# A change to a kernel

A Trainium2 kernel in Tile. Each change is traced through the code before it is run; then its result is given, and at the end why.

## The inputs

From the reference program:

~~~python
D_MODEL = 1024
BATCH = 1
SEQ = 2048
DEPTH = 2
GRID_W = 64
CTX_LEN = 256
ROPE_THETA = 10000.0
Q_BLOCK = 128
EPS = 1e-6
A_HEADS = 8
A_NOPE = 64
A_ROPE = 32
A_V = 64
A_Q_RANK = 384
A_KV_RANK = 256
A_WIDTH = A_HEADS * A_V
A_SCALE = (A_NOPE + A_ROPE) ** -0.5
B_HEADS = 8
B_KV_HEADS = 2
B_GROUP = B_HEADS // B_KV_HEADS
B_HD = 64
B_WIDTH = B_HEADS * B_HD
B_SCALE = B_HD ** -0.5
EVEN_WIDTH = A_WIDTH + B_WIDTH
EVEN_SPLITS = [A_Q_RANK, A_KV_RANK, A_ROPE, A_WIDTH,
               B_HEADS * B_HD, B_KV_HEADS * B_HD, B_KV_HEADS * B_HD, B_WIDTH]
EVEN_IN = sum(EVEN_SPLITS)
C_CHUNK = 128
C_GROUPS = 8
C_WIDTH = 1024
C_GROUP_W = C_WIDTH // C_GROUPS
ODD_IN = 3 * C_WIDTH
N_EVEN = (DEPTH + 1) // 2
N_ODD = DEPTH // 2
DEEPNORM_ALPHA = (2 * DEPTH) ** 0.25
DEEPNORM_BETA = (8 * DEPTH) ** -0.25
kernel_name = 'hybrid_mla_gqa_gmlp_prefix_dit'
_drawn_inputs = setup_inputs
def setup_inputs(seed: int = 0) -> dict:
    key = jax.random.key(seed)
    ks = iter(jax.random.split(key, 32))
    D = D_MODEL
    def nrm(shape, scale):
        return jax.random.normal(next(ks), shape, jnp.float32) * scale
    def gain(shape):
        return 1.0 + nrm(shape, 0.05)
    return {
        'x': nrm((BATCH, SEQ, D), 1.0),
        'c': nrm((BATCH, D), 1.0),
        'ctx': nrm((BATCH, CTX_LEN, D), 1.0),
        'c_ctx': nrm((D,), 1.0),
        'e_w_mod': nrm((N_EVEN, D, 3 * D), D ** -0.5),
        'e_b_mod': nrm((N_EVEN, 3 * D), 0.02),
        'e_w_in': nrm((N_EVEN, D, EVEN_IN), D ** -0.5),
        'e_a_q_norm': gain((N_EVEN, A_Q_RANK)),
        'e_a_kv_norm': gain((N_EVEN, A_KV_RANK)),
        'e_a_w_uq': nrm((N_EVEN, A_Q_RANK, A_HEADS * (A_NOPE + A_ROPE)), A_Q_RANK ** -0.5),
        'e_a_w_ukv': nrm((N_EVEN, A_KV_RANK, A_HEADS * (A_NOPE + A_V)), A_KV_RANK ** -0.5),
        'e_b_q_norm': gain((N_EVEN, B_HD)),
        'e_b_k_norm': gain((N_EVEN, B_HD)),
        'e_w_out': nrm((N_EVEN, EVEN_WIDTH, D), EVEN_WIDTH ** -0.5 * DEEPNORM_BETA),
        'e_ln_g': gain((N_EVEN, D)),
        'e_ln_b': nrm((N_EVEN, D), 0.02),
        'o_w_mod': nrm((N_ODD, D, 3 * D), D ** -0.5),
        'o_b_mod': nrm((N_ODD, 3 * D), 0.02),
        'o_w_in': nrm((N_ODD, D, ODD_IN), D ** -0.5),
        'o_v_ln_g': gain((N_ODD, C_WIDTH)),
        'o_v_ln_b': nrm((N_ODD, C_WIDTH), 0.02),
        'o_w_s': nrm((N_ODD, C_GROUPS, C_CHUNK, C_CHUNK), C_CHUNK ** -0.5),
        'o_b_s': 1.0 + nrm((N_ODD, C_GROUPS, C_CHUNK), 0.02),
        'o_w_out': nrm((N_ODD, C_WIDTH, D), C_WIDTH ** -0.5 * DEEPNORM_BETA),
        'o_ln_g': gain((N_ODD, D)),
        'o_ln_b': nrm((N_ODD, D), 0.02),
    }
def setup_inputs(seed=0):
    import zlib
    import numpy as np
    out = dict(_drawn_inputs(seed))
    spreads = {}
    factors = {'ctx': 8.0,
     'c_ctx': 4.175,
     'e_b_mod': 8.0,
     'e_a_q_norm': 8.0,
     'e_a_kv_norm': 8.0,
     'e_a_w_uq': 5.875,
     'e_b_q_norm': 8.0,
     'e_b_k_norm': 8.0,
     'e_ln_b': 2.789,
     'o_b_mod': 5.175,
     'o_v_ln_g': 7.101,
     'o_v_ln_b': 8.0,
     'o_b_s': 8.0,
     'o_ln_b': 2.811}
    for name, (base, spread) in spreads.items():
        noise = np.random.default_rng([zlib.crc32(name.encode()), seed]).standard_normal(out[name].shape)
        drawn = base * np.exp(spread * noise) if base else spread * noise
        out[name] = __import__('jax').numpy.asarray(drawn.astype(out[name].dtype))
    for name, factor in factors.items():
        out[name] = (out[name] * factor).astype(out[name].dtype)
    return out
~~~

## The kernel

This version passes the check below. Parts that the changes do not touch are left out, as marked.

~~~python
# ... lines 1 to 3 stand in the diff
import concourse.bacc as bacc
import concourse.bass as bass
import concourse.tile as tile
from concourse import mybir
from concourse.bass_utils import run_bass_kernel_spmd
F32 = mybir.dt.float32
F32R = mybir.dt.float32r
AF = mybir.ActivationFunctionType
ALU = mybir.AluOpType
AX = mybir.AxisListType
PSUM = bass.MemoryType.PSUM
P = 128
D = 1024
NK = D // P
SEQ = 2048
CTX = 256
NT = SEQ + CTX
NTT = NT // P
CH = 512
EPS = 1e-6
NH = 8
QR, KVR = 384, 256
NOPE, ROPE, DV = 64, 32, 64
HD = 64
SA = (NOPE + ROPE) ** -0.5
SB = HD ** -0.5
ALPHA = 4 ** 0.25
SHUF_B = [(j + 16) % 32 for j in range(32)]
SHUF_A = [(j // 16) * 16 + (j + 8) % 16 for j in range(32)]
class Env:
    pass
def consts(e):
    nc, I = e.nc, e.ins
    g = e.glob
    e.ident = g.tile([P, P], F32, name="ident")
    nc.sync.dma_start(e.ident, I["ident"])
    e.ones = g.tile([P, P], F32, name="ones")
    nc.vector.memset(e.ones, 1.0)
# ... lines 42 to 50 stand in the diff
    with tc.tile_pool(name="p1c", bufs=1) as cp, tc.tile_pool(name="p1", bufs=2, reuse_waits="tile") as sp, \
            tc.tile_pool(name="p1ps", bufs=1, space=PSUM, reuse_waits="tile") as pp:
        ap = early.enter_context(tc.tile_pool(name="p1a", bufs=2, side="right", reuse_waits="tile"))
        sc = cp.tile([P, NK, 2], F32, name="sc")
        nc.sync.dma_start(sc, I["cc"])
        nc.scalar.activation(sc, sc, AF.Silu)
        bmod = cp.tile([P, 16], F32, name="bmod")
        nc.sync.dma_start(bmod, I["bmod"])
# ... lines 59 to 68 stand in the diff
            src = I["ctxT"] if c < 0 else I["xT"][:, c * CH:(c + 1) * CH]
            src = src.rearrange("(k p) t -> p k t", p=P)
            r = sp.tile([P, 2, CH], F32, name="xr", tag=tag, bufs=bufs)
            nc.sync.dma_start(r[:, :, :CTX if c < 0 else CH], src[:, 2 * kk:2 * kk + 2, :])
            return r
        ring = [("wr", 2), ("wh", 3), ("wl", 3), ("wh", 3), ("wl", 3), ("wh", 3), ("wl", 3), ("wr", 2)]
        mps = pp.tile([P, 16, 2], F32, name="mps", tag="misc", bufs=2)
        for j in range(4):
            ps = pp.tile([P, CH], F32, name="ps", tag="ps", bufs=4)
            for kk in range(4):
                tag, bufs = ring[(4 * j + kk) % 8]
                w = sp.tile([P, 2, CH], F32, name="wr", tag=tag, bufs=bufs)
                nc.sync.dma_start(w, I["e_w_mod"].rearrange("(k p) f -> p k f", p=P)[:, 2 * kk:2 * kk + 2, j * CH:(j + 1) * CH])
                for k in range(2):
                    nc.tensor.matmul(ps[:2, :], lhsT=sc[:, 2 * kk + k, :], rhs=w[:, k, :],
                                     start=kk + k == 0, stop=kk + k == 4)
            mrow = ap.tile([2, CH], F32, name="mrow", tag="sq", bufs=4)
            nc.scalar.activation(mrow, ps[:2, :], AF.Copy)
            for i in range(4):
                nc.tensor.transpose(mps[:, 4 * j + i, :], mrow[:, i * P:(i + 1) * P], e.ident[:2, :2])
            if j == 2:
                raw = {(c, kk): raws(c, kk, "xl", 9) for c in (-1, 0) for kk in range(4)}
        md = cp.tile([P, 2, 16], F32, name="md")
# ... lines 92 to 98 stand in the diff
                n *= s
            nc.sync.dma_start(w[:, :n], src)
            h = sp.tile([P, 1024], F32R, name="wh", tag="wh", bufs=3)
            l = sp.tile([P, 1024], F32R, name="wl", tag="wl", bufs=3)
            nc.gpsimd.tensor_scalar(out=h[:, :n], in0=w[:, :n], scalar1=1.0, scalar2=0.0, op0=ALU.mult, op1=ALU.add)
            nc.vector.tensor_tensor(out=l[:, :n], in0=w[:, :n], in1=h[:, :n].bitcast(F32), op=ALU.subtract)
            if len(shape) == 3:
                return tuple(t[:, :n].rearrange("p (a b) -> p a b", a=shape[1]) for t in (h, l))
            return tuple(t[:, :n].rearrange("p (a b c) -> p a b c", a=shape[1], b=shape[2]) for t in (h, l))
        def acts(c):
            n = CTX if c < 0 else CH
            pool, bufs = (ap, 4) if c < 0 else (sp, 9)
            tag = "xc" if c < 0 else "x"
            ci = 1 if c < 0 else 0
            H, L = [], []
            for kk in range(4):
                r = raw[c, kk] if (c, kk) in raw else raws(c, kk)
                h = pool.tile([P, 2, n], F32R, name="xh", tag=tag + "h", bufs=bufs)
                l = pool.tile([P, 2, n], F32R, name="xl", tag=tag + "l", bufs=bufs)
                for k in range(2 * kk, 2 * kk + 2):
                    nc.scalar.activation(r[:, k % 2, :n], r[:, k % 2, :n], AF.Identity, scale=md[:, ci, 8 + k:9 + k],
                                         bias=md[:, ci, k:k + 1])
                nc.gpsimd.tensor_scalar(out=h, in0=r[:, :, :n], scalar1=1.0, scalar2=0.0, op0=ALU.mult, op1=ALU.add)
                nc.vector.tensor_tensor(out=l, in0=r[:, :, :n], in1=h.bitcast(F32), op=ALU.subtract)
                H += [h[:, k, :] for k in range(2)]
                L += [l[:, k, :] for k in range(2)]
            return H, L, n
        def mm3(out, wh, wl, xh, xl, ks):
            n = len(ks)
            for i, k in enumerate(ks):
                nc.tensor.matmul(out, lhsT=wh(k), rhs=xh(k), start=i == 0, stop=False)
                nc.tensor.matmul(out, lhsT=wh(k), rhs=xl(k), start=False, stop=False)
                nc.tensor.matmul(out, lhsT=wl(k), rhs=xh(k), start=False, stop=i == n - 1)
        def gemm(w, x, m=P):
            h, l, n = x
# ... lines 134 to 140 stand in the diff
            m, n = y.shape
            o = sp.tile([P, 2, CH], F32R, name="oo", tag="oo", bufs=3)[:m, :, :n]
            split(e, o[:, 0, :], o[:, 1, :], y)
            nc.sync.dma_start(dst.rearrange("s p t -> p s t"), o.bitcast(F32))
        def rope(t, c, tab, mask):
            m, n = t.shape
            C, S = tab[c]
            s = tmp(m, n, "sq", 4)
            nc.vector.stream_shuffle(s, t, mask=mask)
            nc.gpsimd.tensor_tensor(out=t, in0=t, in1=C[:m], op=ALU.mult)
            nc.vector.tensor_tensor(out=s, in0=s, in1=S[:m], op=ALU.mult)
            nc.vector.tensor_tensor(out=t, in0=t, in1=s, op=ALU.add)
        def tables(name, chunks):
            r = {}
            for c in chunks:
                C = ap.tile([P, CH], F32, name="tc", tag="tc", bufs=2)
                S = ap.tile([P, CH], F32, name="ts", tag="ts", bufs=2)
                nc.sync.dma_start(C, I["cos" + name][:, c * CH:(c + 1) * CH])
# ... lines 159 to 187 stand in the diff
                n = ps.shape[1]
# ... lines 189 to 199 stand in the diff
                n = ps.shape[1]
                a = n // P
                t = tmp(P, n, "t", 6)
                nc.scalar.activation(t, ps, AF.Copy)
                pt = pp.tile([P, CH], F32, name="pt", tag="misc", bufs=2)
                for i in range(a):
                    nc.tensor.transpose(pt[:, i * P:(i + 1) * P], t[:, i * P:(i + 1) * P], e.ident)
                vt = ap.tile([P, 4, 2, 2, DV], F32R, name="vt", tag="vt", bufs=3)
                src = pt.rearrange("p (a g d) -> p a g d", a=4, g=2)[:, :a]
                split(e, vt[:, :a, :, 0, :], vt[:, :a, :, 1, :], src)
# ... lines 210 to 215 stand in the diff
                    ps = gemm(w, X[c])
# ... lines 217 to 224 stand in the diff
            ts, sqs, C2 = {}, {}, {}
            for j in range(2):
                w = weights(I["w1"][6 + j], [P, NK, P])
                for c in xs:
                    ps = gemm(w, X[c])
                    n = ps.shape[1]
                    sq, t = tmp(P, n, "sq", 4), tmp(P, n, "t", 6)
                    nc.scalar.activation(sq, ps, AF.Square)
                    nc.scalar.activation(t, ps, AF.Copy, scale=gkv[:, j:j + 1])
                    ts[c, j] = t
                    if j == 0:
# ... lines 236 to 258 stand in the diff
                for j in range(4):
                    ps = pp.tile([P, CH], F32, name="ps", tag="ps", bufs=4)[:, :n]
# ... lines 261 to 266 stand in the diff
                for a in range(n // P):
                    ps = pp.tile([P, CH], F32, name="ps", tag="ps", bufs=4)
                    mm3(ps, lambda k: C2[c, k][0][:, a * P:(a + 1) * P], lambda k: C2[c, k][1][:, a * P:(a + 1) * P],
                        lambda k: wv[0][:, k, :], lambda k: wv[1][:, k, :], range(2))
                    vt = ap.tile([P, NH, 2, DV], F32R, name="va", tag="vt", bufs=3)
# ... lines 272 to 277 stand in the diff
                for c in qs:
                    ps = gemm(w, X[c])
                    sq, t = tmp(P, CH, "sq", 4), tmp(P, CH, "t", 6)
                    nc.scalar.activation(sq, ps, AF.Square)
                    nc.scalar.activation(t, ps, AF.Copy, scale=gq[:, j:j + 1])
                    if j == 0:
                        sqs[c] = sq
                    else:
# ... lines 286 to 305 stand in the diff
                    query_norms()
                for i in range(2):
                    for c in qs:
                        cs = slice(c * CH, (c + 1) * CH)
                        ps = pp.tile([P, CH], F32, name="ps", tag="ps", bufs=4)
                        mm3(ps, lambda k: w[0][:, i, k, :], lambda k: w[1][:, i, k, :],
                            lambda k: C3[c, k][0], lambda k: C3[c, k][1], range(3))
                        if s < 2:
                            j = 2 * s + i
                            put(ps, e.QN[:, j * P:(j + 1) * P, cs])
                        else:
                            t = tmp(P, CH, "t", 6)
# ... lines 318 to 351 stand in the diff
        g += [e.kp.tile([P, 2, CH], F32R, name="q", tag="q", bufs=2) for u in range(2)]
    else:
        g += [e.carry.tile([P, 4, CH], F32R, name="xc", tag="xc", bufs=1)]
    r, i = Ring(), 0
    r.groups = []
    for t in g:
        n = t.shape[1] // 2
        r.groups.append((i, n, t.rearrange("p (k s) t -> p k s t", s=2)))
        r += [(t[:, 2 * k, :], t[:, 2 * k + 1, :]) for k in range(n)]
        i += n
    return r
class Ring(list):
    pass
def z_load(e, b, group, queue=None):
    i, n, t = group
    cs = slice(b * CH, (b + 1) * CH)
    q = queue or e.nc.sync
    t = t.bitcast(F32)
    q.dma_start(t[:, :, 1, :], e.O[i * P:(i + n) * P, cs].rearrange("(k p) t -> p k t", p=P))
    for u in range(2):
        r = e.R1[2 * i:2 * (i + n), cs].rearrange("(k u) t -> u k t", u=2)[u]
        q.dma_start(t[u * DV:(u + 1) * DV, :, 0, :], r.partition_broadcast(DV))
# ... lines 374 to 386 stand in the diff
    K = e.kp.tile([P, 2, NT], F32R, name="k", tag="k", bufs=2)
    V = e.kp.tile([P, NTT, P], F32R, name="v", tag="v", bufs=2)
    if h < NH:
        load(e, K[:NOPE], e.KA[:, h * NOPE:(h + 1) * NOPE, :].rearrange("s p t -> p s t"))
        load(e, K[NOPE:NOPE + ROPE], e.KR.rearrange("s p t -> p s t"))
        load(e, V, e.VA[h])
    else:
        g = (h - NH) // 4
        for u in range(2):
            load(e, K[u * HD:(u + 1) * HD], e.KB[:, g * HD:(g + 1) * HD, :].rearrange("s p t -> p s t"))
        load(e, V, e.VB[g])
    return [K[:, i, :] for i in range(2)], V
def queries(e, h, g):
    cs = slice(g * CH, (g + 1) * CH)
# ... lines 401 to 410 left out
def attention(e):
    nc, tc = e.nc, e.tc
    SC, EC = 768, 768
    LAG, LEAD, EGAP = 3, 6, 2.25
    with tc.tile_pool(name="atc", bufs=1, reuse_waits="tile") as cp, \
            tc.tile_pool(name="at", bufs=2, reuse_waits="tile") as sp, \
            tc.tile_pool(name="atps", bufs=1, space=PSUM, reuse_waits="tile") as pp:
        e.sums = cp.tile([P, SEQ // P, 2 * NH], F32, name="sums")
        e.parts = cp.tile([P, SEQ // P, 2 * NH, 3], F32, name="parts")
        NG = SEQ // CH
        work = [(h, g) for h in range(2 * NH) for g in range(NG)]
        kv, qs, prs, stats, pts = {}, {}, {}, {}, {}
        acc, gates = {}, {}
        kv[0], qs[0] = e.first
        def score(n, c):
# ... lines 426 to 436 left out
            js = slice(j * P, (j + 1) * P)
# ... lines 438 to 450 left out
            if c == 2:
                nc.vector.tensor_reduce(out=stats[n][:, 3:4], in_=stats[n][:, 0:3], axis=AX.X, op=ALU.max, negate=True)
        def expo(n, c):
            i, j = divmod(n, 4)
            h, g = work[i]
            x = prs[n][:, c * EC:(c + 1) * EC]
            nc.scalar.activation(x, x, AF.Exp, bias=stats[n][:, 3:4], accum_out=e.parts[:, 4 * g + j, h, c:c + 1])
        def turn(s):
            i, t = divmod(s, NTT)
            pt = pp.tile([P, CH], F32, name="pt", tag="pt", bufs=3)
            for j in range(4):
                nc.tensor.transpose(pt[:, j * P:(j + 1) * P], prs[4 * i + j][:, t * P:(t + 1) * P], e.ident)
            ph = sp.tile([P, CH], F32R, name="ph", tag="ph", bufs=LAG + 2)
            pl = sp.tile([P, CH], F32R, name="pl", tag="pl", bufs=LAG + 2)
# ... lines 465 to 472 stand in the diff
        def mul(s):
            i, t = divmod(s, NTT)
            h, g = work[i]
            if t == 0:
                gates[i] = sp.tile([P, CH], F32, name="gt", tag="gt", bufs=2)
                nc.sync.dma_start(gates[i][:DV], e.G[h * DV:(h + 1) * DV, g * CH:(g + 1) * CH])
                acc[i] = pp.tile([P, CH], F32, name="o", tag="o", bufs=1)
            for u, p in enumerate(pts.pop(s)):
                nc.tensor.matmul(acc[i], lhsT=kv[h][1][:, t, :], rhs=p, start=t + u == 0, stop=t + u == NTT)
            if t == NTT - 1:
                ob = sp.tile([P, CH], F32, name="ob", tag="ob", bufs=2)
                o = acc.pop(i)
                nc.scalar.activation(ob[:DV], o[DV:], AF.Copy)
                nc.vector.tensor_tensor(out=ob[:DV], in0=o[:DV], in1=ob[:DV], op=ALU.add)
                (nc.vector if i >= len(work) - NG else nc.gpsimd).tensor_tensor(out=ob[:DV], in0=ob[:DV], in1=gates.pop(i)[:DV], op=ALU.mult)
                (nc.scalar if i == len(work) - 1 else nc.sync).dma_start(e.O[h * DV:(h + 1) * DV, g * CH:(g + 1) * CH], ob[:DV])
        def recip(b):
            qs = slice(4 * b, 4 * b + 4)
            nc.vector.tensor_reduce(out=e.sums[:, qs, :], in_=e.parts[:, qs], axis=AX.X, op=ALU.add)
            nc.vector.reciprocal(e.sums[:, qs, :], e.sums[:, qs, :])
            rp = pp.tile([P, CH], F32, name="rp", tag="pt", bufs=3)
# ... lines 494 to 497 left out
            cs = slice(b * CH, (b + 1) * CH)
# ... lines 499 to 518 left out
        for k in range(NK):
            units.append((end - (NG - 1) * NTT + 4 * k + 12, 5, lambda k: z_split(e, e.Z[0][k], sp.tile([P, CH], F32, name="zt", tag="zt", bufs=2), True), k))
        for u in sorted(units, key=lambda u: u[:2]):
            u[2](*u[3:])
def phase3(e):
    nc, tc, I = e.nc, e.tc, e.ins
    NB = SEQ // CH
    with tc.tile_pool(name="p3", bufs=2, reuse_waits="tile") as sp, \
            tc.tile_pool(name="p3c", bufs=1, reuse_waits="tile") as cp, \
            tc.tile_pool(name="p3ps", bufs=1, space=PSUM, reuse_waits="tile") as pp:
        def row(src, name):
            t = cp.tile([P, D], F32, name=name)
            nc.sync.dma_start(t, src.partition_broadcast(P))
            return t
        def column(src, name):
            t = cp.tile([P, NK], F32, name=name)
# ... lines 535 to 542 stand in the diff
                nc.gpsimd.tensor_scalar(out=C[n], in0=C[n], scalar1=ALPHA, scalar2=0.0, op0=ALU.mult, op1=ALU.add)
            mg, mb = column(I["rows"][0], "mg"), column(I["rows"][1], "mb")
            sh, s1 = column(e.M[1], "sh"), column(e.M[2], "s1")
            nc.vector.tensor_scalar(out=s1, in0=s1, scalar1=1.0, scalar2=None, op0=ALU.add)
            nc.vector.tensor_tensor(out=mg, in0=mg, in1=s1, op=ALU.mult)
            nc.vector.tensor_tensor(out=mb, in0=mb, in1=s1, op=ALU.mult)
            nc.vector.tensor_tensor(out=mb, in0=mb, in1=sh, op=ALU.add)
            C["mg"], C["mb"] = mg, mb
        def late_constants():
            C["vg"], C["vb"] = row(I["rows"][2], "vg"), row(I["rows"][3], "vb")
            C["bs"] = cp.tile([P, 8], F32, name="bs")
            nc.sync.dma_start(C["bs"], I["bs"])
            C["wsh"] = cp.tile([P, 8, P], F32R, name="wsh")
            C["wsl"] = cp.tile([P, 8, P], F32R, name="wsl")
            w = sp.tile([P, 8, P], F32, name="w", tag="w", bufs=2)
            nc.sync.dma_start(w, I["wsT"])
# ... lines 559 to 571 stand in the diff
            view = src.rearrange("(k p) f -> p k f", p=P)
            for cc in range(2):
                cs = slice(c0 + cc * CH, c0 + (cc + 1) * CH)
                ps = [pp.tile([P, CH], F32, name="acc", tag="acc", bufs=6) for t in range(4)]
                def mul(t, kk, w):
                    ts = slice(t * P, (t + 1) * P)
                    for k in range(2):
                        h, l = X[2 * kk + k]
                        first, last = kk + k == 0, kk + k == 4
                        nc.tensor.matmul(ps[t], lhsT=h[:, ts], rhs=w[0][:, k, :], start=first, stop=False)
                        nc.tensor.matmul(ps[t], lhsT=h[:, ts], rhs=w[1][:, k, :], start=False, stop=False)
                        nc.tensor.matmul(ps[t], lhsT=l[:, ts], rhs=w[0][:, k, :], start=False, stop=last)
                    if kk == 3:
# ... lines 585 to 599 left out
        def stats(x):
            st = sp.tile([P, 2, 6], F32, name="st", tag="st", bufs=2)
            for i in range(2):
                nc.vector.bn_stats(st[:, i, :], x[:, i * CH:(i + 1) * CH])
            mv = sp.tile([P, 2], F32, name="mv", tag="mv", bufs=2)
            nc.vector.bn_aggr(mv, st)
            nc.scalar.activation(mv[:, 1:2], mv[:, 1:2], AF.Sqrt, bias=e.eps)
            nc.vector.reciprocal(mv[:, 1:2], mv[:, 1:2])
            return mv[:, 0:1], mv[:, 1:2]
        def norm(x, g, b):
            m, r = stats(x)
            nc.vector.scalar_tensor_tensor(out=x, in0=x, scalar=m, in1=g, op0=ALU.subtract, op1=ALU.mult)
# ... lines 612 to 619 stand in the diff
                nc.vector.tensor_tensor(out=y, in0=ps, in1=C["gate_e"][:, cs], op=ALU.mult)
                nc.vector.scalar_tensor_tensor(out=xr[t][:, cs], in0=xr[t][:, cs], scalar=ALPHA, in1=y, op0=ALU.mult, op1=ALU.add)
                if cc == 1:
                    m, r = stats(xr[t])
                    nc.vector.tensor_scalar(out=xr[t], in0=xr[t], scalar1=m, scalar2=r, op0=ALU.subtract, op1=ALU.mult)
            token_major(Z, I["e_w_out"], 0, evac, halfway, b == 0, pre)
            if b == 0:
                constants()
            for k in range(NK):
                pt = pp.tile([P, CH], F32, name="tp", tag="tp", bufs=2)
                for t in range(4):
                    nc.tensor.transpose(pt[:, t * P:(t + 1) * P], xr[t][:, k * P:(k + 1) * P], e.ident)
                y = tmp("y", 3)
                nc.scalar.activation(y, pt, AF.Identity, scale=C["mg"][:, k:k + 1], bias=C["mb"][:, k:k + 1])
                split(e, *X[k], y)
        def odd_in(b, X, Z, T, v):
# ... lines 636 to 659 left out
            for j in range(16):
                w = weights(I["wug"][j], NK)
                ps = pp.tile([P, CH], F32, name="acc", tag="acc", bufs=6)
# ... lines 663 to 684 left out
                if 4 <= j < 8:
                    nc.gpsimd.tensor_tensor(out=T[:, j - 4, :], in0=T[:, j - 4, :], in1=C["eg"], op=ALU.mult)
                    nc.gpsimd.tensor_tensor(out=T[:, j - 4, :], in0=T[:, j - 4, :], in1=C["eb"], op=ALU.add)
            gated(7, st)
            return U
        def odd_split(U, Z):
            for u, z in zip(U, Z):
                split(e, *z, u)
        def odd_out(b, Z, T):
            xr = [T[:, t, :] for t in range(4)]
            def evac(t, cc, ps):
                cs = slice(cc * CH, (cc + 1) * CH)
                y = tmp("y", 3)
                nc.vector.tensor_tensor(out=y, in0=ps, in1=C["gate_o"][:, cs], op=ALU.mult)
                nc.vector.tensor_tensor(out=xr[t][:, cs], in0=xr[t][:, cs], in1=y, op=ALU.add)
                if cc == 1:
# ... lines 701 to 710 stand in the diff
        for b in range(NB):
            U = odd_in(b, X, Z, T, V)
            if b + 1 < NB:
                even_out(b + 1, Z, Z, V, lambda: odd_split(U, X))
            else:
                odd_split(U, X)
            odd_out(b, X, T)
            X, Z, T, V = Z, X, V, T
def scratch(e):
    tc = e.tc
    e.KA = tc.dram_tile([2, NH * NOPE, NT], F32, name="KA")
    e.KR = tc.dram_tile([2, ROPE, NT], F32, name="KR")
    e.KB = tc.dram_tile([2, P, NT], F32, name="KB")
# ... lines 724 to 728 left out
    e.G = tc.dram_tile([D, SEQ], F32, name="G")
    e.O = tc.dram_tile([D, SEQ], F32, name="O")
    e.R1 = tc.dram_tile([2 * NH, SEQ], F32, name="R1")
    e.M = tc.dram_tile([4, D], F32, name="M")
def program(nc, ins, out, upto=9):
    e = Env()
    e.nc, e.ins, e.out = nc, ins, out
    with tile.TileContext(nc) as tc:
        e.tc = tc
        scratch(e)
        with tc.tile_pool(name="glob", bufs=1) as g, ExitStack() as stay:
# ... lines 740 to 746 left out
            with tc.tile_pool(name="carry", bufs=1, reuse_waits="tile") as e.carry:
# ... lines 748 to 753 left out
def rope_tables(d_rot, reps):
    f4 = np.float32
    half = d_rot // 2
# ... lines 757 to 759 left out
    C = np.zeros((d_rot, SEQ), f4)
    S = np.zeros((d_rot, SEQ), f4)
# ... lines 762 to 770 left out
def layout(a):
# ... lines 772 to 781 left out
    r["w1"] = tiles(w[:, cols])
# ... lines 783 to 786 left out
    bones = np.zeros((P, P), f4)
# ... lines 788 to 790 left out
    sel = np.zeros((P, 5, 9), f4)
# ... lines 792 to 819 left out
def kernel(**inputs):
# ... lines 821 to 823 left out
    ins = {k: nc.dram_tensor("in_" + k, v.shape, F32, kind="ExternalInput").ap() for k, v in r.items()}
# ... lines 825 to 828 left out
~~~

## The check

Each version is built for the chip and then run in the instruction-level simulator with its race detector on. The run must end, and the outputs must be finite and agree with the reference within bounds. A version can fail by a data race, a semaphore race, a deadlock, NaN or inf, wrong values, a read of memory that it has not written, or a refusal by the build. The simulator fills memory that was never written with NaN and refuses most reads of bytes that still belong to an earlier tile. Tile gives a tile its slot at its first write; tiles of one tag take their slots in the order in which the code first writes them, while other ready work may be reordered; a deadlock over slots is found when the kernel is built.

## Change 1, to the kernel above

~~~diff
--- before.py
+++ after.py
@@ -1,3 +1,4 @@
+import itertools
 import math
 from contextlib import ExitStack
 import numpy as np
@@ -42,9 +43,13 @@
     e.eps = g.tile([P, 1], F32, name="eps")
     nc.vector.memset(e.eps, EPS)
     e.rq = g.tile([P, SEQ // P, 9], F32, name="rq")
-def split(e, h, l, src):
-    e.nc.scalar.activation(h, src, AF.Copy)
-    e.nc.vector.tensor_tensor(out=l, in0=src, in1=h.bitcast(F32), op=ALU.subtract)
+def split(e, h, l, src, pool=False):
+    if pool:
+        e.nc.gpsimd.tensor_scalar(out=h, in0=src, scalar1=1.0, scalar2=0.0, op0=ALU.mult, op1=ALU.add)
+        e.nc.gpsimd.tensor_tensor(out=l, in0=src, in1=h.bitcast(F32), op=ALU.subtract)
+    else:
+        e.nc.scalar.activation(h, src, AF.Copy)
+        e.nc.vector.tensor_tensor(out=l, in0=src, in1=h.bitcast(F32), op=ALU.subtract)
 def phase1(e):
     nc, tc, I = e.nc, e.tc, e.ins
     early = ExitStack()
@@ -59,10 +64,20 @@
         gains = cp.tile([P, 7], F32, name="gains")
         nc.sync.dma_start(gains, I["gains"])
         gq, gkv, gbq, gbk = gains[:, 0:3], gains[:, 3:5], gains[:, 5:6], gains[:, 6:7]
-        bones = cp.tile([P, P], F32, name="bones")
-        nc.sync.dma_start(bones, I["bones"])
-        sel = cp.tile([P, 5, 9], F32, name="sel")
-        nc.sync.dma_start(sel, I["sel"])
+        def exact(shape, name, src):
+            t = ap.tile(shape, F32, name=name + "0", tag="sq", bufs=4)
+            nc.sync.dma_start(t, src)
+            r = cp.tile(shape, F32R, name=name)
+            nc.scalar.activation(r, t, AF.Copy)
+            return r
+        bones = exact([P, P], "bones", I["bones"])
+        ones = cp.tile([P, P], F32R, name="ones")
+        nc.scalar.activation(ones, e.ones, AF.Copy)
+        pick = cp.tile([P, 2, 2], F32, name="pick")
+        nc.vector.memset(pick, 0.0)
+        for i in range(2):
+            nc.vector.memset(pick[:, i, i:i + 1], 1.0)
+        sel = exact([P, 5, 9], "sel", I["sel"])
         nrm = cp.tile([9, 1], F32, name="nrm")
         nc.sync.dma_start(nrm, I["nrm"])
         def raws(c, kk, tag="xr", bufs=2):
@@ -92,7 +107,11 @@
         for c in range(2):
             nc.vector.tensor_tensor(out=md[:, c, :], in0=mps[:, :, c], in1=bmod, op=ALU.add)
         nc.vector.tensor_scalar(out=md[:, :, 8:], in0=md[:, :, 8:], scalar1=1.0, scalar2=None, op0=ALU.add)
+        aside, rate = [], 0
         def weights(src, shape):
+            for f in aside[:rate]:
+                f()
+            del aside[:rate]
             w = sp.tile([P, 1024], F32, name="wr", tag="wr", bufs=2)
             n = 1
             for s in shape[1:]:
@@ -134,7 +153,15 @@
             ps = pp.tile([P, CH], F32, name="ps", tag="ps", bufs=4)
             mm3(ps[:m, :n], lambda k: w[0][:, k, :m], lambda k: w[1][:, k, :m],
                 lambda k: h[k], lambda k: l[k], range(NK))
+            if n == CH:
+                flush()
             return ps[:m, :n]
+        queue = []
+        def flush():
+            now = queue[:]
+            queue.clear()
+            for f in now:
+                f()
         def tmp(m, n, tag, bufs=2):
             return (ap if tag == "sq" else sp).tile([P, CH], F32, name=tag, tag=tag, bufs=bufs)[:m, :n]
         def put(y, dst):
@@ -159,29 +186,67 @@
                 nc.sync.dma_start(S, I["sin" + name][:, c * CH:(c + 1) * CH])
                 r[c] = (C, S)
             return r
-        def rnorm(sq, lhs, n, width):
+        def halves(sq):
+            n = sq.shape[1]
+            o = sp.tile([P, 2, CH], F32R, name="oq", tag="oo", bufs=3)[:, :, :n]
+            nc.scalar.activation(o[:, 0, :], sq, AF.Copy)
+            nc.gpsimd.tensor_tensor(out=o[:, 1, :], in0=sq, in1=o[:, 0, :].bitcast(F32), op=ALU.subtract)
+            return o
+        def join(out, lhs, o, first=True, last=True):
+            for i in range(2):
+                nc.tensor.matmul(out, lhsT=lhs, rhs=o[:, i, :], start=first and i == 0, stop=last and i == 1,
+                                 skip_group_check=True)
+        def rnorm(o, lhs, n, width):
             ss = pp.tile([P, CH], F32, name="ss", tag="misc", bufs=2)
-            for i, s in enumerate(sq):
-                nc.tensor.matmul(ss[:, :n], lhsT=lhs, rhs=s, start=i == 0, stop=i == len(sq) - 1)
+            join(ss[:, :n], lhs, o)
             r = tmp(P, n, "sq", 4)
             nc.scalar.activation(r, ss[:, :n], AF.Sqrt, scale=1.0 / width, bias=e.eps)
             nc.vector.reciprocal(r, r)
             return r
         def koff(c):
             return 0 if c < 0 else CTX + c * CH
+        def later_rows(r0):
+            acc, bias = {}, []
+            def add(r, k):
+                src = I["e_w_mod"][:, 2 * D:] if r == 0 else I["o_w_mod"][:, (r - 1) * D:r * D]
+                w = sp.tile([P, D], F32, name="wr", tag="xr", bufs=2)
+                nc.sync.dma_start(w, src[k * P:(k + 1) * P, :])
+                if k == 0:
+                    acc[r] = [ap.tile([P, CH], F32, name="acc", tag="xc" + "hl"[r % 2], bufs=4) for i in range(2)]
+                for i in range(2):
+                    a, x = acc[r][i], w[:, i * CH:(i + 1) * CH]
+                    if k == 0:
+                        nc.vector.tensor_scalar(out=a, in0=x, scalar1=sc[:, k, 0:1], scalar2=None, op0=ALU.mult)
+                    else:
+                        nc.vector.scalar_tensor_tensor(out=a, in0=x, scalar=sc[:, k, 0:1], in1=a, op0=ALU.mult, op1=ALU.add)
+            def finish():
+                for i in range(2):
+                    b = sp.tile([2, CH], F32, name="mb", tag="t", bufs=6)
+                    cs = slice(i * CH, (i + 1) * CH)
+                    nc.sync.dma_start(b, I["bmod_later"][r0:r0 + 2, cs])
+                    ps = pp.tile([P, CH], F32, name="rows", tag="misc", bufs=2)
+                    for u in range(2):
+                        nc.tensor.matmul(ps[:2, :], lhsT=pick[:, u, :], rhs=acc[r0 + u][i], start=u == 0, stop=u == 1)
+                    nc.vector.tensor_tensor(out=b, in0=ps[:2, :], in1=b, op=ALU.add)
+                    nc.gpsimd.dma_start(e.M[r0:r0 + 2, cs], b)
+            return [lambda r=r, k=k: add(r, k) for r in (r0, r0 + 1) for k in range(NK)] + [lambda: queue.append(finish)]
         for half in range(2):
             xs = [-1, 0, 1] if half == 0 else [2, 3]
             qs = [c for c in xs if c >= 0]
             X = {c: acts(c) for c in xs}
             tab = tables("B", qs)
-            ssq = {c: pp.tile([P, CH], F32, name="ssq", tag="ssq", bufs=2) for c in qs}
-            def gate(j):
-                w = weights(I["w1"][11 + j], [P, NK, P])
+            def gates(js):
+                w = {}
                 for c in qs:
-                    ps = gemm(w, X[c])
-                    t = tmp(P, CH, "t", 6)
-                    nc.scalar.activation(t, ps, AF.Silu)
-                    nc.sync.dma_start(e.G[j * P:(j + 1) * P, c * CH:(c + 1) * CH], t)
+                    for j in js:
+                        if j not in w:
+                            w[j] = weights(I["w1"][11 + j], [P, NK, P])
+                        ps = gemm(w[j], X[c])
+                        t = tmp(P, CH, "t", 6)
+                        nc.scalar.activation(t, ps, AF.Silu)
+                        nc.sync.dma_start(e.G[j * P:(j + 1) * P, c * CH:(c + 1) * CH], t)
+                        yield
+            gate = itertools.chain(*(gates(js) for js in ((0,), (1,), (2,), (3,), (4,), (5,), (6, 7))))
             w = weights(I["w1"][0], [P, NK, P])
             for c in xs:
                 ps = gemm(w, X[c])
@@ -189,11 +254,13 @@
                 sq, t = tmp(P, n, "sq", 4), tmp(P, n, "t", 6)
                 nc.scalar.activation(sq, ps, AF.Square)
                 nc.scalar.activation(t, ps, AF.Copy, scale=gbk)
-                r = rnorm([sq], bones, n, HD)
-                nc.vector.tensor_tensor(out=t, in0=t, in1=r, op=ALU.mult)
-                if c >= 0:
-                    rope(t, c, tab, SHUF_B)
-                put(t, e.KB[:, :, koff(c):koff(c) + n])
+                def finish(c=c, n=n, o=halves(sq), t=t, tab=tab):
+                    r = rnorm(o, bones, n, HD)
+                    nc.vector.tensor_tensor(out=t, in0=t, in1=r, op=ALU.mult)
+                    if c >= 0:
+                        rope(t, c, tab, SHUF_B)
+                    put(t, e.KB[:, :, koff(c):koff(c) + n])
+                queue.append(finish)
             w = weights(I["w1"][1], [P, NK, P])
             for c in xs:
                 ps = gemm(w, X[c])
@@ -210,6 +277,9 @@
                 t0 = koff(c) // P
                 for g in range(2):
                     nc.sync.dma_start(e.VB[g, :, t0:t0 + a, :], vt[:, :a, g].rearrange("p a s d -> p a (s d)").bitcast(F32))
+            if half == 1:
+                aside, rate = later_rows(2), 2
+            ssq = {c: pp.tile([P, CH], F32, name="ssq", tag="ssq", bufs=2) for c in qs}
             for j in range(4):
                 w = weights(I["w1"][2 + j], [P, NK, P])
                 for c in qs:
@@ -217,8 +287,7 @@
                     sq, t = tmp(P, CH, "sq", 4), tmp(P, CH, "t", 6)
                     nc.scalar.activation(sq, ps, AF.Square)
                     nc.scalar.activation(t, ps, AF.Copy, scale=gbq)
-                    nc.tensor.matmul(ssq[c][:9, :], lhsT=sel[:, j, :], rhs=sq, start=j == 0, stop=False,
-                                     skip_group_check=True)
+                    queue.append(lambda c=c, j=j, o=halves(sq): join(ssq[c][:9, :], sel[:, j, :], o, j == 0, False))
                     rope(t, c, tab, SHUF_B)
                     put(t, e.QB[:, j * P:(j + 1) * P, c * CH:(c + 1) * CH])
             unit = lambda: tuple(ap.tile([P, CH], F32R, name="c" + q, tag="c" + q, bufs=6) for q in "hl")
@@ -236,23 +305,16 @@
                         sqs[c] = sq
                     else:
                         nc.gpsimd.tensor_tensor(out=sqs[c], in0=sqs[c], in1=sq, op=ALU.add)
-                        r = rnorm([sqs[c]], e.ones, n, KVR)
-                        for i in range(2):
-                            t = ts[c, i]
-                            nc.vector.tensor_tensor(out=t, in0=t, in1=r, op=ALU.mult)
-                            C2[c, i] = h, l = unit()
-                            split(e, h[:, :n], l[:, :n], t)
-            tab = tables("A", qs)
-            w = weights(I["wkr"], [P, NK, ROPE])
-            for c in xs:
-                ps = gemm(w, X[c], ROPE)
-                n = ps.shape[1]
-                t = tmp(ROPE, n, "t", 6)
-                nc.scalar.activation(t, ps, AF.Copy)
-                if c >= 0:
-                    rope(t, c, tab, SHUF_A)
-                put(t, e.KR[:, :, koff(c):koff(c) + n])
-            gate(0)
+                        def finish(c=c, n=n, o=halves(sqs[c])):
+                            r = rnorm(o, ones, n, KVR)
+                            for i in range(2):
+                                t = ts[c, i]
+                                nc.vector.tensor_tensor(out=t, in0=t, in1=r, op=ALU.mult)
+                                C2[c, i] = h, l = unit()
+                                split(e, h[:, :n], l[:, :n], t)
+                        queue.append(finish)
+            next(gate)
+            next(gate)
             wk = weights(I["ukvn"], [P, 2, 4 * P])
             for c in xs:
                 n = CTX if c < 0 else CH
@@ -261,6 +323,7 @@
                     mm3(ps, lambda k: wk[0][:, k, j * P:(j + 1) * P], lambda k: wk[1][:, k, j * P:(j + 1) * P],
                         lambda k: C2[c, k][0][:, :n], lambda k: C2[c, k][1][:, :n], range(2))
                     put(ps, e.KA[:, j * P:(j + 1) * P, koff(c):koff(c) + n])
+                next(gate)
             wv = weights(I["ukvv"], [P, 2, CH])
             for c in xs:
                 n = CTX if c < 0 else CH
@@ -272,6 +335,29 @@
                     split(e, vt[:, :, 0, :], vt[:, :, 1, :], ps.rearrange("p (h d) -> p h d", h=NH))
                     nc.sync.dma_start(e.VA[:, :, koff(c) // P + a, :].rearrange("h p d -> p h d"),
                                       vt.rearrange("p h s d -> p h (s d)").bitcast(F32))
+                next(gate)
+            tab = tables("A", qs)
+            w = sp.tile([P, NK, ROPE], F32, name="wr", tag="wr", bufs=2)
+            nc.sync.dma_start(w, I["wkr"])
+            hl = sp.tile([P, NK, 2, ROPE], F32R, name="wh", tag="wh", bufs=3)
+            split(e, hl[:, :, 0, :], hl[:, :, 1, :], w)
+            for c in xs:
+                xh, xl, n = X[c]
+                ps = pp.tile([P, CH], F32, name="ps", tag="ps", bufs=4)[:, :n]
+                for k in range(NK):
+                    for x in (xh, xl):
+                        nc.tensor.matmul(ps[:2 * ROPE], lhsT=hl[:, k].rearrange("p s d -> p (s d)"), rhs=x[k],
+                                         start=k == 0 and x is xh, stop=k == NK - 1 and x is xl)
+                if n == CH:
+                    flush()
+                t = tmp(ROPE, n, "t", 6)
+                nc.scalar.activation(t, ps[ROPE:2 * ROPE], AF.Copy)
+                nc.vector.tensor_tensor(out=t, in0=ps[:ROPE], in1=t, op=ALU.add)
+                if c >= 0:
+                    rope(t, c, tab, SHUF_A)
+                put(t, e.KR[:, :, koff(c):koff(c) + n])
+            if half == 0:
+                aside, rate = later_rows(0), 2
             C3 = {}
             for j in range(3):
                 w = weights(I["w1"][8 + j], [P, NK, P])
@@ -286,20 +372,23 @@
                         nc.gpsimd.tensor_tensor(out=sqs[c], in0=sqs[c], in1=sq, op=ALU.add)
                     C3[c, j] = unit()
                     split(e, *C3[c, j], t)
+                    if j == 2:
+                        sqs[c] = halves(sqs[c])
             def query_norms():
                 for c in qs:
-                    nc.tensor.matmul(ssq[c][:9, :], lhsT=sel[:, 4, :], rhs=sqs[c], start=False, stop=True,
-                                     skip_group_check=True)
+                    join(ssq[c][:9, :], sel[:, 4, :], sqs[c], False, True)
                     rr = ap.tile([9, CH], F32, name="rr", tag="sq", bufs=4)
                     nc.scalar.activation(rr, ssq[c][:9, :], AF.Sqrt, scale=nrm, bias=e.eps[:9])
-                    rp = pp.tile([P, 4, 9], F32, name="rp", tag="misc", bufs=2)
-                    for i in range(4):
-                        nc.tensor.transpose(rp[:, i, :], rr[:, i * P:(i + 1) * P], e.ident[:9, :9])
-                    rt = sp.tile([P, 4, 9], F32, name="rqt", tag="rqt", bufs=1)
-                    nc.vector.reciprocal(rt, rp)
-                    nc.vector.tensor_scalar(out=e.rq[:, 4 * c:4 * c + 4, 0:8], in0=rt[:, :, 0:8], scalar1=SB, scalar2=None, op0=ALU.mult)
-                    nc.vector.tensor_scalar(out=e.rq[:, 4 * c:4 * c + 4, 8:9], in0=rt[:, :, 8:9], scalar1=SA, scalar2=None, op0=ALU.mult)
-            gate(1)
+                    def finish(c=c, rr=rr):
+                        rp = pp.tile([P, 4, 9], F32, name="rp", tag="misc", bufs=2)
+                        for i in range(4):
+                            nc.tensor.transpose(rp[:, i, :], rr[:, i * P:(i + 1) * P], e.ident[:9, :9])
+                        rt = sp.tile([P, 4, 9], F32, name="rqt", tag="rqt", bufs=1)
+                        nc.vector.reciprocal(rt, rp)
+                        nc.vector.tensor_scalar(out=e.rq[:, 4 * c:4 * c + 4, 0:8], in0=rt[:, :, 0:8], scalar1=SB, scalar2=None, op0=ALU.mult)
+                        nc.vector.tensor_scalar(out=e.rq[:, 4 * c:4 * c + 4, 8:9], in0=rt[:, :, 8:9], scalar1=SA, scalar2=None, op0=ALU.mult)
+                    queue.append(finish)
+            next(gate)
             for s in range(3):
                 w = weights(I["uq"][s], [P, 2, 3, P])
                 if s == 1:
@@ -318,34 +407,17 @@
                             nc.scalar.activation(t, ps, AF.Copy)
                             rope(t, c, tab, SHUF_A)
                             put(t, e.QP[:, i * P:(i + 1) * P, cs])
+                    flush()
             if half == 1:
+                assert not aside
+                flush()
                 early.close()
                 e.kp = e.stay.enter_context(tc.tile_pool(name="kv", bufs=2, side="right", reuse_waits="tile"))
-            for j in range(8):
-                if j > 1:
-                    gate(j)
-                if half == 1 and j == 3:
+            for i, _ in enumerate(gate):
+                if half == 1 and i == 1:
                     e.first = keys(e, 0), queries(e, 0, 0)
-                r = 2 * half + j // 4
-                src = I["e_w_mod"][:, 2 * D:] if r == 0 else I["o_w_mod"][:, (r - 1) * D:r * D]
-                if j % 4 == 0:
-                    acc = sp.tile([P, D], F32, name="acc", tag="oo", bufs=3)
-                for k in range(j % 4 * 2, j % 4 * 2 + 2):
-                    w = sp.tile([P, D], F32, name="wr", tag="xr", bufs=2)
-                    nc.sync.dma_start(w, src[k * P:(k + 1) * P, :])
-                    if k == 0:
-                        nc.vector.tensor_scalar(out=acc, in0=w, scalar1=sc[:, k, 0:1], scalar2=None, op0=ALU.mult)
-                    else:
-                        nc.vector.scalar_tensor_tensor(out=acc, in0=w, scalar=sc[:, k, 0:1], in1=acc, op0=ALU.mult, op1=ALU.add)
-                if j % 4 == 3:
-                    for i in range(2):
-                        cs = slice(i * CH, (i + 1) * CH)
-                        ps = pp.tile([P, CH], F32, name="mr", tag="misc", bufs=2)
-                        nc.tensor.matmul(ps[:1, :], lhsT=e.ones[:, 0:1], rhs=acc[:, cs], start=True, stop=True)
-                        b = sp.tile([1, CH], F32, name="mb", tag="t", bufs=6)
-                        nc.sync.dma_start(b, I["bmod_later"][r:r + 1, cs])
-                        nc.vector.tensor_tensor(out=b, in0=ps[:1, :], in1=b, op=ALU.add)
-                        nc.sync.dma_start(e.M[r:r + 1, cs], b)
+            assert not aside
+        flush()
 def ring(e, last):
     g = [e.kp.tile([P, 8, CH], F32R, name="k", tag="k", bufs=2), e.kp.tile([P, 4, CH], F32R, name="v", tag="v", bufs=2)]
     if last:
@@ -374,13 +446,8 @@
 def z_split(e, hl, z, pool=False):
     nc = e.nc
     h, l = hl
-    if pool:
-        nc.gpsimd.tensor_tensor(out=z, in0=l.bitcast(F32), in1=h.bitcast(F32), op=ALU.mult)
-        nc.gpsimd.tensor_scalar(out=h, in0=z, scalar1=1.0, scalar2=0.0, op0=ALU.mult, op1=ALU.add)
-        nc.gpsimd.tensor_tensor(out=l, in0=z, in1=h.bitcast(F32), op=ALU.subtract)
-    else:
-        nc.vector.tensor_tensor(out=z, in0=l.bitcast(F32), in1=h.bitcast(F32), op=ALU.mult)
-        split(e, h, l, z)
+    (nc.gpsimd if pool else nc.vector).tensor_tensor(out=z, in0=l.bitcast(F32), in1=h.bitcast(F32), op=ALU.mult)
+    split(e, h, l, z, pool)
 def load(e, dst, src):
     e.nc.sync.dma_start(dst.bitcast(F32), src)
 def keys(e, h):
@@ -465,8 +532,7 @@
             if t % 9 == 8 and i < len(work) - NG:
                 pf = sp.tile([P, CH], F32, name="pf", tag="pf", bufs=2)
                 nc.scalar.activation(pf, pt, AF.Copy)
-                nc.gpsimd.tensor_scalar(out=ph, in0=pf, scalar1=1.0, scalar2=0.0, op0=ALU.mult, op1=ALU.add)
-                nc.gpsimd.tensor_tensor(out=pl, in0=pf, in1=ph.bitcast(F32), op=ALU.subtract)
+                split(e, ph, pl, pf, True)
             else:
                 split(e, ph, pl, pt)
             pts[s] = (ph, pl)
@@ -535,8 +601,6 @@
             nc.sync.dma_start(t, src.rearrange("(k p) -> p k", p=P))
             return t
         C = {}
-        def early_constants():
-            C["gate_e"] = row(e.M[0], "gate_e")
         def constants():
             C["eg"], C["eb"] = row(I["rows"][0], "eg"), row(I["rows"][1], "eb")
             for n in ("eg", "eb"):
@@ -559,13 +623,18 @@
             split(e, C["wsh"], C["wsl"], w)
             C["gate_o"] = row(e.M[3], "gate_o")
             C["og"], C["ob"] = row(I["rows"][4], "og"), row(I["rows"][5], "ob")
-        def weights(src, a, hl=None):
-            w = sp.tile([P, 1024], F32, name="w", tag="w", bufs=2)
+        def wtile(q):
+            return sp.tile([P, 1024], F32R if q else F32, name="w" + q, tag="w" + q, bufs=3 if q else 2)
+        def weights(src, a, hl=None, w=None, pool=False):
+            w = w or wtile("")
             nc.sync.dma_start(w.rearrange("p (a b) -> p a b", a=a), src)
-            h, l = hl or (sp.tile([P, 1024], F32R, name="w" + q, tag="w" + q, bufs=3) for q in "hl")
+            h, l = hl or (wtile(q) for q in "hl")
             with tc.high_priority():
-                split(e, h, l, w)
+                split(e, h, l, w, pool)
             return tuple(t.rearrange("p (a b) -> p a b", a=a) for t in (h, l))
+        def residual(b, T, q):
+            for t in range(4):
+                q.dma_start(T[:, t, :], I["x"][(4 * b + t) * P:(4 * b + t + 1) * P, :])
         def tmp(tag, bufs=2):
             return sp.tile([P, CH], F32, name=tag, tag=tag, bufs=bufs)
         def token_major(X, src, c0, evac, halfway=None, stagger=False, pre=()):
@@ -612,8 +681,8 @@
             nc.vector.scalar_tensor_tensor(out=x, in0=x, scalar=r, in1=b, op0=ALU.mult, op1=ALU.add)
         def even_out(b, Z, X, T, halfway=None, stagger=False, pre=()):
             xr = [T[:, t, :] for t in range(4)]
-            for t in range(4):
-                (nc.gpsimd if b else nc.sync).dma_start(xr[t], I["x"][(4 * b + t) * P:(4 * b + t + 1) * P, :])
+            if b:
+                residual(b, T, nc.gpsimd)
             def evac(t, cc, ps):
                 cs = slice(cc * CH, (cc + 1) * CH)
                 y = tmp("y", 3)
@@ -701,10 +770,16 @@
                     norm(xr[t], C["og"], C["ob"])
                     nc.gpsimd.dma_start(e.out[(4 * b + t) * P:(4 * b + t + 1) * P, :], xr[t])
             token_major(Z, I["o_w_out"], 0, evac, stagger=b == NB - 1)
-        pre = [weights(I["e_w_out"].rearrange("(k p) f -> p k f", p=P)[:, 2 * kk:2 * kk + 2, :CH], 2) for kk in range(2)]
+        w, h = ([wtile(q) for i in range(2)] for q in ("", "h"))
+        ge, T = (sp.tile(x, F32, name=n, bufs=1) for n, x in (("gate_e", [P, D]), ("t", [P, 4, D])))
+        l = [wtile("l") for i in range(2)]
+        pre = [weights(I["e_w_out"].rearrange("(k p) f -> p k f", p=P)[:, 2 * kk:2 * kk + 2, :CH], 2, (h[kk], l[kk]), w[kk], True)
+               for kk in range(2)]
+        C["gate_e"] = ge
+        nc.sync.dma_start(ge, e.M[0].partition_broadcast(P))
+        residual(0, T, nc.sync)
+        V = sp.tile([P, 4, D], F32, name="v", bufs=1)
         A, B = e.Z[0], ring(e, True)
-        early_constants()
-        T, V = (cp.tile([P, 4, D], F32, name=n) for n in "tv")
         even_out(0, A, B, T, pre=pre)
         late_constants()
         X, Z = B, A
~~~

### Trace

1. Hunks in order.
- `itertools` import.
- `split` gains `pool`.
- `exact` makes `bones` and `sel` F32R through ap tag "sq"; new cp tiles `ones` (F32R) and `pick` [P,2,2].
- `weights` drains `aside[:rate]`; `gemm` calls `flush()` when n is 512.
- `halves` takes tag "oo"; `join` does two matmuls; `rnorm` takes halves.
- `later_rows` moves the modulation rows into ap tags "xch"/"xcl", "xr", "t" and bank tag "misc".
- Gates become a chained generator; the finishes of K, C2 and the query norms are queued; `ssq` is allocated later.
- wkr moves after wv, with high and low parts packed in 64 stationary columns.
- `z_split` and `turn` call `split(..., True)`.
- Phase 3: `wtile`, `residual`; `gate_e`, `t` and `v` move from cp to sp.

2. `exact`: the DMA writes t, ACT copies it into r. Tag "sq" has 2 KiB slots (from `mrow`, `tmp`); 512 B and 180 B fit. `ones` reads `e.ones`, memset in `consts`. Each F32R operand of `join` is written as F32R: `bones`, `sel`, `ones` and `o[:, 0, :]` by ACT, `o[:, 1, :]` by gpsimd from SBUF only. Rounding of `sel` loses nothing if its entries are 0/1; the lines that fill it are left out, while `nrm` carries the per-row scale and `1.0 / width` the other.

3. Space in phase 1, in bytes per partition. sp: xr 8192, xh and xl 73728, wr/wh/wl 32768, oo 12288, t 12288, rqt 160, so 139424. ap: sq 8192, xch/xcl 16384, tc/ts 8192, vt 12288, ch/cl 24576, so 69632. glob as printed: 512+512+32+576=1632. cp before: 64+64+32+512+192+32+128=1024. That is 211712; `ones` and `pick` add 544, giving 212256. The Trainium skill's SBUF page puts the usable part at about 208 KiB, 212992. It fits by a few hundred bytes on printed tiles; glob allocations in lines left out are not counted.

4. Does deferral exhaust "oo" (3 slots)? K, half 0: c=-1 has n=256, no flush; halves takes oo1 and finish(-1) is queued. c=0: the gemm flushes, `join` reads oo1, `put` takes oo2; halves takes oo3. c=1: the flush reads oo3, `put` takes oo4 into oo1's slot. finish(1) runs at V's c=0. QB: halves a, put b; the next gemm runs join(a) before the next put. At C3 j=2 both `sqs[c]` become halves, holding two slots until `query_norms` at s=1; puts of s=0 use the third, each freed by its own DMA. No later oo is needed for the join, so no cycle.

5. "sq" (4) and "t" (6). gkv, half 0: three sq held after j=0; j=1, c=-1 takes the fourth, is added and halved, freeing two. c=0 flushes finish(-1), whose `r` takes one. Fine. ts holds 3, then 4; the flush at c=0 releases two before the t at c=0 is written, or the six just suffice. In `query_norms` two `rr` hold sq slots; s=1 only does puts, and `flush()` after each `i` releases them before the ropes of s=2. `rqt` with one slot is filled and consumed per c in order.

6. Is C2 written before its read? finish(-1) runs at j=1, c=0; finish(0) at c=1; finish(1) at the first `next(gate)`, whose gemm on a 512 chunk flushes. wk follows. In half 1, finish(2) runs at c=3 and finish(3) at that same `next`. The closures bind c, n, o, t and tab by default; `ts` and `C2` are rebound only in the next half, after flushing. K's finish(1) keeps table B.

7. Gate and aside counts. There are 16 yields per half. Half 0: 2+3+3+1=9, leaving 7. Half 1: 2+2+2+1=7, leaving 9, so i==1 occurs. `later_rows` gives 17 items, nine `weights` calls at rate 2. Half 0 after its assignment: 3 (C3), 1 (gate 4), 3 (uq), gates 5, 6, 7: ten; the ninth, gate 6, queues `finish`, flushed by its gemm. Half 1: 4+2+1+1 and gate 1 make nine, long before `early.close()`. Both asserts hold, and nothing after the close touches ap: the remaining gates use sp tag "t", and the queue is emptied by the `flush()` before the close.

8. wh/wl with three slots, in half 0: wk, g1 and g2 are live or done inside the wk loop; wv takes the slot of wk or g1, whichever is released first; g3 takes the other; `hl` needs only one more after wv. `hl` is 512 elements in a 1024 slot. No cycle.

9. `later_rows` in "xch": X[-1] uses all four slots, last read in the wkr loop of half 0. The acc writes begin afterwards, in C3's `weights`. `pick[:, u, :]` is [1,0] or [0,1], so two accumulating fp32 matmuls put row r0 in partition 0 and r0+1 in partition 1. Bias rows and `e.M[r0:r0 + 2, cs]` match. All four rows are stored before phase 3 reads them through tracked DRAM tiles.

10. ssq accumulation: start is set only for j=0, i=0; each chunk has its own bank of its own tag, 2+2+4=8 banks. The Trainium skill's PSUM page says a second first-flag would clear the bank's bits; here no other group enters it. The joins run in queue order on TensorE, and the last one in `query_norms` comes after j=3's, flushed by gkv's first 512 gemm.

11. wkr: `hl[:, k]` as [P,64] yields rows 0-31 from high weights and 32-63 from low, both with xh and xl. ACT reads PSUM partitions 32-63 into SBUF 0-31; VectorE then adds PSUM rows 0-31 and `t`: one PSUM input, legal. ACT and VectorE touch different quadrants of the bank and `t` orders them. The extra low-low term only improves the value.

12. Phase 3. `weights(..., (h[kk], l[kk]), w[kk], True)` gives gpsimd SBUF operands only. `residual(0, T, nc.sync)` replaces the b=0 load and `if b:` covers the rest, so T is loaded once per block. `gate_e` is filled before `even_out(0)`. V is passed to `odd_in`, whose lines are left out; its role is unchanged. Could sp's names "t" and "v" collide with another tag? The other printed sp tags are gate_e, w, wh, wl, st, mv, y; the rest is not printed.

13. Remaining: `z_split` and `turn` produce the same instructions as before.

14. Weighing: no fault was followed to a failure. The riskiest new access is the wk matmul's read of C2 after deferral, closed by `if n == CH: flush()` in the first `next(gate)`. Residual doubt lies in the margin of a few hundred bytes and the left-out lines. The forecast is a pass.

Verdict before the run: it passes the check (chance of passing: 82 in 100).

### Result

The version passed the check.

## Why change 1 passed

A near version produced NaN or inf:

~~~text
NonfiniteError: M_68 has 131072 nan elements, 100%
~~~

From that version to this one:

~~~diff
--- before.py
+++ after.py
@@ -357,4 +357,6 @@
                     rope(t, c, tab, SHUF_A)
                 put(t, e.KR[:, :, koff(c):koff(c) + n])
+            if half == 0:
+                aside, rate = later_rows(0), 2
             C3 = {}
             for j in range(3):
@@ -408,14 +410,13 @@
                     flush()
             if half == 1:
-                for f in aside:
-                    f()
+                assert not aside
                 flush()
                 early.close()
                 e.kp = e.stay.enter_context(tc.tile_pool(name="kv", bufs=2, side="right", reuse_waits="tile"))
-            else:
-                aside, rate = later_rows(0), 3
             for i, _ in enumerate(gate):
                 if half == 1 and i == 1:
                     e.first = keys(e, 0), queries(e, 0, 0)
+            assert not aside
+        flush()
 def ring(e, last):
     g = [e.kp.tile([P, 8, CH], F32R, name="k", tag="k", bufs=2), e.kp.tile([P, 4, CH], F32R, name="v", tag="v", bufs=2)]
~~~

The easiest break is `weights`: it drains `aside[:rate]` and nothing in it forces the list empty before half 1 executes `aside, rate = later_rows(2), 2`, which discards whatever is left.

`later_rows` returns 17 items, the last being `queue.append(finish)`, the only item that leads to the store into `e.M[r0:r0 + 2, cs]`.

In the passing version `later_rows(0), 2` is set before C3. Nine draining calls are needed; half 0 still makes ten: three for C3, gate 4, three for uq, gates 5, 6 and 7. The ninth, gate 6, queues `finish`, and its gemm flushes it. `assert not aside` guards this.

The near version set `later_rows(0), 3` only after uq. Calls left: gates 5, 6 and 7, then half 1's `w1[0]` and `w1[1]`, five in all, so 15 of 17 items. The reassignment dropped the last `add` and the queueing of `finish`, so rows 0 and 1 of `e.M` were never stored.

The message fits: 131072 is 128 × 1024, one row read through `e.M[0].partition_broadcast(P)`. The message does not name the reader; likely it is the `gate_e` load.

The deciding rule is the code's own call count; the NaN fill of unwritten memory is the check's.

On a chip. No chip run of this version is shown, and a pass in the simulator leaves that open.

The trace in hindsight. The forecast was right. Step 7 decided it: 17 items, nine calls, ten available in half 0, `finish` queued at gate 6, and nine calls in half 1 by gate 1; every count agrees with the code. Step 9's statement that all four `e.M` rows are stored rests on that count. 

The result settles the two doubts of step 14: the phase 1 space, 212256 of about 208 KiB on printed tiles, did build, and the left-out lines held no fault the check sees. Step 2 rested on unprinted `sel` entries, step 3 on unprinted glob allocations and step 12 on unprinted sp tags.

To carry over. When work is drained from a list by a fixed number of items per call, count the calls between each assignment of the list and the next, and check that the item that stores the result runs before the list is replaced.
